# A change to a kernel

A Trainium2 kernel in raw Bass. Each change is traced through the code before it is run; then its result is given, and at the end why.

## The inputs

From the reference program:

~~~python
D_MODEL = 1024
BATCH = 1
SEQ = 256
DEPTH = 2
CHUNK = 64
Q_BLOCK = 128
N_A_LAYERS = DEPTH // 2
N_B_LAYERS = DEPTH - N_A_LAYERS
SSM_GROUP = 16
SSM_GROUPS = D_MODEL // SSM_GROUP
SSM_STATE = 64
DT_MIN = 0.001
DT_MAX = 0.1
N_HEADS = 16
QK_NOPE_DIM = 64
QK_ROPE_DIM = 32
V_HEAD_DIM = 64
Q_LORA_RANK = 256
KV_LORA_RANK = 256
ROPE_THETA = 10000.0
ATTN_SCALE = 1.0 / math.sqrt(QK_NOPE_DIM + QK_ROPE_DIM)
D_FF = ((8 * D_MODEL + 3 * 256 - 1) // (3 * 256)) * 256
EPS = 1e-6
DEPTH_2 = 1
N_META = 16
BLOCK_Q = 128
META_PAD = BLOCK_Q - N_META
ATTN_HEADS = 8
HEAD_DIM = 64
ATTN_WIDTH = ATTN_HEADS * HEAD_DIM
CONV_GROUPS = 8
CONV_WIDTH = 512
CONV_K = 3
D_FF_2 = 2816
NORM_EPS = 1e-6
IN_SPLITS = (ATTN_WIDTH, ATTN_WIDTH, ATTN_WIDTH, ATTN_HEADS,
             CONV_WIDTH, CONV_WIDTH, CONV_WIDTH, D_MODEL, D_MODEL)
IN_COLS = ATTN_WIDTH * 3 + ATTN_HEADS + CONV_WIDTH * 3 + D_MODEL * 2
_drawn_inputs = setup_inputs
def setup_inputs(seed=0):
    out = dict(first_inputs(seed))
    for name, value in second_inputs(seed + 1).items():
        if name != "x":
            out[name + "_2"] = value
    return out
def setup_inputs(seed=0):
    import zlib
    import numpy as np
    out = dict(_drawn_inputs(seed))
    spreads = {}
    factors = {'norm1_g': 8.0,
     'norm2_g': 4.294,
     's5_lam_re': 200.0,
     's5_log_dt': 2.708,
     's5_b_re': 3.537,
     's5_b_im': 3.44,
     's5_c_re': 3.438,
     's5_c_im': 3.49,
     's5_b_glu': 8.0,
     'kv_ada_b': 6.524,
     'kv_norm_g': 8.0,
     'kv_a_norm_g': 8.0,
     'k_nope_norm_g': 8.0,
     'k_rope_norm_g': 8.0,
     'mla_q_norm_g': 8.0,
     'mla_q_nope_norm_g': 8.0,
     'mla_q_rope_norm_g': 8.0,
     'b_forget_2': 95.088,
     'g_ffn2_post_2': 16.714,
     'meta_tokens_2': 6.545,
     'g_ffn1_pre_2': 8.0,
     'g_ffn1_post_2': 8.0,
     'g_mix_pre_2': 4.634,
     'g_mix_post_2': 7.512,
     'g_ffn2_pre_2': 3.071}
    for name, (base, spread) in spreads.items():
        noise = np.random.default_rng([zlib.crc32(name.encode()), seed]).standard_normal(out[name].shape)
        drawn = base * np.exp(spread * noise) if base else spread * noise
        out[name] = __import__('jax').numpy.asarray(drawn.astype(out[name].dtype))
    for name, factor in factors.items():
        out[name] = (out[name] * factor).astype(out[name].dtype)
    return out
~~~

## The kernel

This version passes the check below. Parts that the changes do not touch are left out, as marked.

~~~python
import math
import numpy as np
import concourse.bass as bass
from concourse import mybir
from contextlib import ExitStack
D = 1024
SEQ = 256
NMETA = 16
TALL = SEQ + NMETA
F = 2816
P = 128
KT = D // P
FT = F // P
# ... lines 14 to 17 left out
GROUPS, GCH, NST = 64, 16, 64
# ... lines 19 to 80 left out
def build(nc, A, out):
# ... lines 82 to 85 left out
    with ctx:
# ... lines 87 to 107 left out
        HH = sb("HH", [P, KT, TALL], f32r)
# ... lines 109 to 113 left out
        PARTS = sb("PARTS", [P, ARENA_F], f32r)
        PS = ctx.enter_context(nc.psum_tensor("PS", [P, 8, 512], fp32))
# ... lines 116 to 143 left out
        BPOW, _ = arena(at - 4 * 512, 4, PAIRS, GCH)
# ... lines 145 to 185 left out
        HIDH, at = arena(at, FT, TALL, area=PARTS)
# ... lines 187 to 195 left out
        HIDHP, HIDLP = (h.rearrange("p (j two) t -> p j two t", two=2) for h in (HIDH, HIDL))
# ... lines 197 to 209 left out
        CBH, at = arena(at, 4, SEQ, area=PARTS)
# ... lines 211 to 295 left out
        S = {n: sem(n) for n in names}
# ... lines 297 to 321 left out
        def _(sp):
            def take(u, dst, src, iteration=None, per=4):
# ... lines 324 to 326 left out
                sp.dma_start(dst, src).then_inc(w_loaded[u % SLOTS], 16)
# ... lines 328 to 339 left out
            while u < len(UNITS):
# ... lines 341 to 346 left out
                if u == SLOTS:
                    sp.wait_ge(S["vrow_zero"], 1)
                    for name, rows in VROWS:
                        src = A[name]
                        flat = src.rearrange(" ".join("abc"[:len(src.shape)]) + " -> (" + " ".join("abc"[:len(src.shape)]) + ")") \
                            if len(src.shape) > 1 else src
# ... lines 353 to 355 left out
                    for at, parts in ((VAT["q96"], ("mla_q_nope_norm_g", "mla_q_rope_norm_g")),
                                      (VAT["k96"], ("k_nope_norm_g", "k_rope_norm_g"))):
                        for name, c0, n in zip(parts, (0, NOPE), (NOPE, ROPE)):
                            src = A[name] if len(A[name].shape) == 2 else A[name].unsqueeze(0)
                            sp.dma_start(VROW[at % P:at % P + 1, 1, c0:c0 + n], src).then_inc(S["vrow_loaded"], 16)
# ... lines 361 to 453 left out
        def _(act):
# ... lines 455 to 472 left out
            def gained(n, gains, m0, m1):
                x, T = x_of(n), N_TOK[n]
                for m in range(m0, m1):
                    act.wait_ge(S["res_ready"], KT * NORM_IN[n] + m + 1)
                    nc.scalar.activation(HH[:, m, 0:T], x[:, m, :], ACT.Copy, scale=gains[:, m:m + 1]).then_inc(S["norm_hi"], 1)
# ... lines 478 to 489 left out
            def high(n, col=None):
                T = N_TOK[n]
                for m in range(KT):
                    act.wait_ge(S["norm_scaled"], KT * SCALED[n] + m + 1)
                    if col is None:
                        ins = nc.scalar.copy(HH[:, m, 0:T], SQ[:, m, 0:T])
                    else:
                        ins = nc.scalar.activation(HH[:, m, 0:T], SQ[:, m, 0:T], ACT.Identity,
# ... lines 498 to 578 left out
            def row_copy(s):
# ... lines 580 to 585 left out
                if ADA_FRONT <= s < ADA_FRONT + len(ADA_FFN0):
# ... lines 587 to 591 left out
                    src = PS[:, b:b + 2, SEQ:]
                else:
                    src = PS[:, 4, :].rearrange("p (h c) -> p h c", h=2)
                nc.scalar.copy(ROWS[:, s % 2, :].rearrange("p (h c) -> p h c", h=2), src).then_inc(S["row_copied"], 1)
            def c_compact():
                act.wait_ge(S["meta_used"], 1)
                act.wait_ge(S["ct_ready"], 1)
                for i, sign in enumerate((1.0, -1.0)):
                    for g in range(2):
                        rows = slice(64 * g, 64 * g + 64)
                        src = PS[rows, 2 * i:2 * i + 2, :].rearrange("p b (q g c) -> p (b q) g c", g=2, c=GCH)[:, :, g, :]
                        ins = nc.scalar.activation(CRE[rows, i, :, :], src, ACT.Copy, scale=sign)
                ins.then_inc(S["ct_used"], 1)
            def b_blocks(k):
# ... lines 606 to 609 left out
                for i in range(2):
                    if k is not None:
                        act.wait_ge(S["b_pow"], 2 * k + i + 1)
                    src = (BRAW if k is None else BPOW[:, 2 * (k % 2):2 * (k % 2) + 2, :, :])[:, i, :, :]
                    dst = BD[:, i, :, :] if k is None else BDK[:, k % 2, :].rearrange("p (i k c) -> p i k c", i=2, c=32)[:, i, :, :]
                    for g in range(2):
                        ins = nc.scalar.activation(dst[:, :, g * GCH:(g + 1) * GCH], src, ACT.Copy, scale=half[g])
# ... lines 617 to 624 left out
            def bt_out(k):
                for i in range(2):
                    act.wait_ge(S["bt_ready"], 2 * k + i + 1)
                    src = PS[:, 2 * i:2 * i + 2, :].rearrange("p b (k n) -> p (b k) n", n=P)
                    nc.scalar.copy(BT4[k][i], src).then_inc(S["bt_used"], 1)
# ... lines 630 to 632 left out
            def gelu(kt):
# ... lines 634 to 636 left out
                nc.scalar.copy(HH[:, kt, 0:SEQ], SQ[:, kt, 0:SEQ]).then_inc(S["gelu_hi"], 1)
# ... lines 638 to 756 left out
            nc.scalar.copy(HH[:, :, SEQ:SEQ + 2], MOD[:, 48 + ADA_SHIFT2:56 + ADA_SHIFT2].unsqueeze(2).broadcast_to([P, KT, 2]))\
# ... lines 758 to 793 left out
            for i in range(11):
# ... lines 795 to 815 left out
                if i == 4:
                    act.wait_ge(S["conv_raw"], 1)
                    nc.scalar.copy(CBH, SQ[:, 4:8, 0:SEQ]).then_inc(S["conv_hi"], 1)
# ... lines 819 to 823 left out
            for m in range(KT):
                act.wait_ge(S["mix_sum"], m + 1)
                nc.scalar.copy(HH[:, m, 0:SEQ], SQ[:, m, 0:SEQ]).then_inc(S["mix_hi"], 1)
# ... lines 827 to 841 left out
        def _(dve):
# ... lines 843 to 855 left out
            def low(n, gains, col=None):
                rstd(n)
                x, T = x_of(n), N_TOK[n]
                for m in range(KT + 2):
# ... lines 860 to 862 left out
                    if m >= 2:
                        k = m - 2
                        dve.wait_ge(S["norm_hi"], KT * IN_PARTS[n] + k + 1)
                        if col is None:
                            ins = V.tensor_tensor(HL[:, k, 0:T], SQ[:, k, 0:T], HH[:, k, 0:T].bitcast(fp32), SUB)
                        else:
                            ins = V.scalar_tensor_tensor(HL[:, k, 0:T], SQ[:, k, 0:T], MOD[:, col + k:col + k + 1],
                                                         HH[:, k, 0:T].bitcast(fp32), ADD, SUB)
                        ins.then_inc(S["h_ready"], 1)
            def rest(n, gains, m0, m1):
                x, T = x_of(n), N_TOK[n]
                for m in range(m0, m1):
                    dve.wait_ge(S["norm_hi"], KT * IN_PARTS[n] + m + 1)
                    V.scalar_tensor_tensor(HL[:, m, 0:T], x[:, m, :], gains[:, m:m + 1], HH[:, m, 0:T].bitcast(fp32), MUL, SUB)\
# ... lines 877 to 944 left out
                        V.tensor_copy(YB[:, m, 0:T], y).then_inc(S["res_ready"], 1)
# ... lines 946 to 965 left out
                        V.tensor_tensor(x[:, m - 1, :], x[:, m - 1, :], y[:, m - 1, :], ADD).then_inc(S["res_ready"], 1)
# ... lines 967 to 1004 left out
                V.tensor_copy(X[:, 2 * b:2 * b + 2, NMETA:], PS[:, b, :].rearrange("p (m t) -> p m t", m=2)).then_inc(S["res_ready"], 2)
# ... lines 1006 to 1119 left out
            for kt in range(KT):
                dve.wait_ge(S["gelu_hi"], kt + 1)
                V.tensor_tensor(HL[:, kt, 0:SEQ], SQ[:, kt, 0:SEQ], HH[:, kt, 0:SEQ].bitcast(fp32), SUB).then_inc(S["gelu_ready"], 1)
# ... lines 1123 to 1237 left out
            V.tensor_tensor(HL[:, :, SEQ:SEQ + 2], MOD[:, 48 + ADA_SHIFT2:56 + ADA_SHIFT2].unsqueeze(2).broadcast_to([P, KT, 2]),
                            HH[:, :, SEQ:SEQ + 2].bitcast(fp32), SUB)
# ... lines 1240 to 1320 left out
            for i in range(11):
# ... lines 1322 to 1340 left out
                w_lows("gates", i + 2)
                if i < HEADS2:
                    dve.wait_ge(S["s2_exp"], i + 1)
                    link(V.reciprocal(SMALL[:, b + 4:b + 6], SMALL[:, b + 4:b + 6]))
                    for qt, (at, keys) in enumerate(QT2):
                        v = SM2[:, n, at:at + keys]
                        ins = V.tensor_scalar(v, v, SMALL[:, b + 4 + qt:b + 5 + qt], None, MUL)
                    ins.then_inc(S["s2_prob"], 1)
                if i < 3:
                    for m in range(4):
                        w = vec("conv_w_2", 4 * i + m)
                        y = CC[:, m, 0:SEQ]
                        if i == 0:
                            ins = V.tensor_scalar(y, CU[:, m, 0:SEQ], w, None, MUL)
                        else:
                            ins = V.scalar_tensor_tensor(y, CU[:, m, i:i + SEQ], w, y, MUL, ADD)
                    link(ins)
                if i == 3:
                    V.tensor_tensor(SQ[:, 4:8, 0:SEQ], CB[:, :, :], CC[:, :, 0:SEQ], MUL).then_inc(S["conv_raw"], 1)
                if i >= 4 and i % 2 == 0:
                    heads2_low((i - 4) // 2)
                if i == 5:
                    dve.wait_ge(S["conv_hi"], 1)
                    V.tensor_tensor(CBL, SQ[:, 4:8, 0:SEQ], CBH.bitcast(fp32), SUB).then_inc(S["conv_ready"], 1)
            for c in range(2):
                dve.wait_ge(S["unit_done"], AT["attn_br"] + c + 1)
                dve.wait_ge(S["gate_ready"], 2)
                for m in range(4 * c, 4 * c + 7):
                    if m < 4 * c + 4:
                        g = GAT[:, m, :]
                        V.tensor_tensor(g, g, PS[:, m, 0:SEQ], MUL).then_inc(S["mix_part"], 1)
                    if 4 * c + 1 <= m < 4 * c + 5:
                        k = m - 1
                        dve.wait_ge(S["mix_part"], KT + k + 1)
                        V.tensor_tensor(SQ[:, k, 0:SEQ], GAT[:, k, :], GAT[:, KT + k, :], ADD).then_inc(S["mix_sum"], 1)
                    if m >= 4 * c + 3:
                        k = m - 3
                        dve.wait_ge(S["mix_hi"], k + 1)
                        V.tensor_tensor(HL[:, k, 0:SEQ], SQ[:, k, 0:SEQ], HH[:, k, 0:SEQ].bitcast(fp32), SUB)\
                            .then_inc(S["mix_ready"], 1)
                if c == 0:
                    w_lows("w_out", 1)
            w_lows("w_out", 2, 3)
            for m in range(KT):
                if m % 2 == 0:
                    dve.wait_ge(S["unit_done"], AT["w_out"] + m // 2 + 1)
                V.tensor_copy(YB[:, m, 0:SEQ], PS[:, m % 4, 0:SEQ]).then_inc(S["res_ready"], 1)
                if m == 5:
                    w_lows("ffn3", 0, 1)
            post(7, 1, 8, gains("g_ffn2_pre_2"))
            w_lows("ffn3", 2, 3)
            ffn(3)
            down_used(3)
            dve.wait_ge(S["row_std"], 1)
            dve.wait_ge(S["xo_copied"], 4)
            for b in range(4):
                a, c = b // 2, b % 2 * 512
                dve.wait_ge(S["yo_ready"], b + 1)
                V.scalar_tensor_tensor(OUTT[:, a, c:c + 512], PS[:, b, :], RSTD[:, a:a + 1], OUTT[:, a, c:c + 512], MUL, ADD)\
                    .then_inc(S["out_copied"], 1)
        @block.tensor
        def _(pe):
            def mm(o, lhsT, rhs, start, stop):
                return nc.tensor.matmul(o, lhsT, rhs, start=start, stop=stop)
            def loaded(u, i=None):
                n = 16 * (u // SLOTS + 1)
                pe.wait_ge(w_loaded[u % SLOTS], n if i is None else i * 16 + n)
            def stat(n):
                T = N_TOK[n]
                for m in range(KT):
                    pe.wait_ge(S["norm_sq"], KT * n + m + 1)
                    ins = mm(PS[:, STAT_BANK[n], 0:T], ones1024, SQ[:, m, 0:T], m == 0, m == KT - 1)
                ins.then_inc(S["norm_stat"], 1)
            def linear(u, banks, src, T, first=None, k0=0):
                loaded(u)
                _, kts, cols = UNITS[u]
                w = slot(u, kts, cols)
                for t, b in enumerate(banks):
                    for k in range(kts):
                        if first is not None and t == 0:
# ... lines 1421 to 1426 stand in the diff
            def mm3(o, w, x, start, stop):
                (wh, wl), (xh, xl) = w, x
                mm(o, wl, xh, start, False)
                mm(o, wh, xh, False, False)
                return mm(o, wh, xl, False, stop)
            def linear3(u, banks, src, T, first=None):
                split(u)
                _, kts, cols = UNITS[u]
                w = parts(u, kts, cols)
                for t, b in enumerate(banks):
                    for k in range(kts):
                        if first is not None and t == 0:
                            pe.wait_ge(S[first[0]], first[1] + k + 1)
                        ins = mm3(PS[:, b, 0:T] if isinstance(b, int) else b, [v[:, k, t * P:(t + 1) * P] for v in w],
                                  [v[:, k, 0:T] for v in src], k == 0, k == kts - 1)
                ins.then_inc(S["unit_done"], 1)
            def ada_rows(s):
                last = ADA_FRONT + len(ADA_FFN0)
                n = s - ADA_FRONT
                front = s < ADA_FRONT or s >= last
                if s >= 1:
                    pe.wait_ge(S["row_copied"], s if front else s - 1)
                for h in range(2):
                    if s < ADA_FRONT:
                        u = 2 * s + h
                        loaded(u)
                        w = slot(u, KT, 256)
                    else:
                        pe.wait_ge(ada_loaded[h], 16 * (n + 1))
                        w = (ADW if n < len(ADA_FFN0) else ADWM)[:, h, :].rearrange("p (k c) -> p k c", c=256)
                    b, c0 = (4, h * 256) if front else (4 * ((n + 1) % 2) + 2 + h, SEQ)
                    for k in range(KT):
                        g = slice(32 * (k % 4), 32 * (k % 4) + 32)
                        ins = mm(PS[g, b, c0:c0 + 256], CACT[:, k:k + 1].broadcast_to([P, 32]), w[:, k, :], k < 4, k >= 4)
                    if s < ADA_FRONT:
                        ins.then_inc(S["unit_done"], 1)
                    elif h == 1:
                        ins.then_inc(S["ada_rows"], 1)
            def ada_cols(s):
                last = ADA_FRONT + len(ADA_FFN0)
                b, at = (7, 4 * s) if s < ADA_FRONT else (5, 4 * (s - last)) if s >= last else (4 * ((s - ADA_FRONT) % 2) + 2, 0)
                pe.wait_ge(S["row_copied"], s + 1)
                if s >= 4:
                    pe.wait_ge(S["ada_used"], 1)
                for m in range(4):
                    ins = mm(PS[:, b, at + m:at + m + 1], ROWS[:, s % 2, m * P:(m + 1) * P], CN[:, C_SEL:C_SEL + 1], True, True)
                ins.then_inc(S["ada_cols"], 1)
            def outer(u, src, T, first, sides):
                split(u + sides[-1])
                w = [parts(v, KT, 256) for v in (u, u + 1)]
                for k in range(KT):
                    pe.wait_ge(S["h_ready"], first + k + 1)
                    for side in sides:
                        for t in range(2):
                            ins = mm3(PS[:, 2 * side + t, 0:T], [v[:, k, t * P:(t + 1) * P] for v in w[side]],
                                      [v[:, k, 0:T] for v in src], k == 0, k == KT - 1)
                        if k == KT - 1:
                            ins.then_inc(S["unit_done"], 1)
            def ffn(f):
                T, u0, hb = FFN_TOK[f], AT[FFNS[f]], MT * f
                TM = T + 2 if f == 1 else T
                def gate_up(j, q, p, i=None, first=None):
                    if not (isinstance(j, int) and j < 2):
                        if f == 0:
                            pe.wait_ge(S["hid_ready"], j + (hb - 1))
                        else:
                            pe.wait_ge(S["up_read"], j + (hb - MT - 1))
                    step = ADA_FRONT + q - 1 if f == 0 and q >= 1 else None
                    if step is not None:
                        ada_rows(step)
                        if q >= 2:
                            ada_cols(step - 1)
                    for side in range(2):
                        u = u0 + 2 * q + side
                        split(u, i)
                        if side == 1 and step is not None:
                            pe.wait_ge(S["row_copied"], step + 1)
                        if f >= 1 and isinstance(j, int) and j == 1 and side == 1:
                            pe.wait_ge(S["norm_std"], FFN_NORM[f] + 1)
                        w = parts(u, KT, 256)
                        for t in range(2):
                            for k in range(KT):
                                if first is not None and side == 0 and t == 0:
                                    pe.wait_ge(S["h_ready"], first + k + 1)
                                ins = mm3(PS[:, 4 * p + 2 * side + t, 0:TM], [v[:, k, t * P:(t + 1) * P] for v in w],
                                          [v[:, k, 0:TM] for v in (HH, HL)], k == 0, k == KT - 1)
# ... lines 1513 to 1515 left out
                else:
                    if f == 1:
                        pe.wait_ge(S["res_ready"], KT * R_WO + 6)
                    if f == 3:
                        outer(u0, (HH, HL), TM, KT * FFN_H[f], (0, 1))
                    else:
                        outer(u0, (HH, HL), TM, KT * FFN_H[f], (0,))
                        outer(u0, (HH, HL), TM, KT * FFN_H[f], (1,))
# ... lines 1524 to 1538 left out
                def down(c, i, h):
# ... lines 1540 to 1542 left out
                    for t in range(2):
                        for k in range(k0, k1):
                            ins = mm3(PS[:, 4 + 2 * (c % 2) + t, 0:T], [v[:, k - k0, t * P:(t + 1) * P] for v in w],
                                      [v[:, k, 0:T] for v in (HIDH, HIDL)], k == 0, k == FT - 1)
# ... lines 1547 to 1575 left out
            def token_major(m0, m1):
# ... lines 1577 to 1584 left out
                for m in range(m0, m1):
                    pe.wait_ge(S["norm_sq"], KT * 9 + m + 1)
                    for a in range(2):
                        ins = mm(PS[:, STAT_BANK[9] + a, SEQ:SEQ + 1], SQ[:, m, a * P:(a + 1) * P], ones1024[:, 0:1], m == 0, m == KT - 1)
# ... lines 1589 to 1625 left out
            def bt_of(k):
                for i in range(2):
# ... lines 1628 to 1632 left out
                    for kt in range(KT):
                        src = BDK[:, k % 2, (i * KT + kt) * P:(i * KT + kt + 1) * P]
                        ins = nc.tensor.transpose(PS[:, 2 * i + kt // 4, (kt % 4) * P:(kt % 4 + 1) * P], src, ident)
# ... lines 1636 to 1645 left out
            def b_u(kt):
# ... lines 1647 to 1651 left out
                for a in range(2):
                    for t in range(CHUNK):
                        for q in range(4):
# ... lines 1655 to 1657 left out
                            ins = mm(PS[:, q, at:at + NCH], BT4[CHUNK - 1 - t][a][rows, kt, :], u, t == 0, t == CHUNK - 1)
                ins.then_inc(S["bu_ready"], 1)
            def taps(d):
                pe.wait_ge(S["bd_zero"], 1)
                pe.wait_ge(S["ct_exp"], d + 1)
                if d == 0:
# ... lines 1664 to 1666 left out
                    for b in (5, 6):
                        mm(PS[:, b, :], CN[:, C_MASK + P:C_MASK + 2 * P], CN[:, C_ID:C_ID + 512], True, True)
                else:
                    pe.wait_ge(S["k_used"], d)
                for kt in range(KT):
                    for i in range(2):
                        for q in range(4):
                            rows = slice(32 * q, 32 * q + 32)
                            c0 = kt % 4 * P + 32 * q
                            ins = mm(PS[rows, 5 + kt // 4, c0:c0 + 32], BD[:, i, 4 * kt + q, :], CT4[d][i][:, kt, rows], i == 0, i == 1)
                ins.then_inc(S["k_ready"], 1)
            def y_of(kt):
# ... lines 1679 to 1684 left out
                for d in range(CHUNK):
                    mm(y[:, :, d:], KW4[d][:, kt, :], u[:, :, 0:CHUNK - d], d == 0, False)
                for t in range(CHUNK):
                    for i in range(2):
                        for q in range(4):
                            rows = slice(32 * q, 32 * q + 32)
                            ins = mm(y[rows, 1:, t], CT4[t][i][:, kt, rows], PC2[kt % 4][:, q, i, 0:NCH - 1], False,
# ... lines 1692 to 1706 left out
            for c in range(4):
                if c >= 2:
                    pe.wait_ge(S["sig_ready"], 2 * (c - 1))
                linear3(AT["glu"] + c, [2 * (c % 2), 2 * (c % 2) + 1], (HH, HL), SEQ, first=("gelu_ready", 0) if c == 0 else None)
# ... lines 1711 to 1716 left out
            for b, (c0, n) in enumerate(((0, P), (P, P), (192, QK1))):
                for k in range(KT):
# ... lines 1719 to 1722 left out
                    ins = mm(PS[0:n, b, 0:SEQ], w[:, k, c0:c0 + n], HK[:, k, :], k == 0, k == KT - 1)
# ... lines 1724 to 1726 left out
            for i, (b, c0) in enumerate(((0, 0), (3, SEQ))):
                for k in range(2):
                    mm(PS[:, 5, c0:c0 + SEQ], ones256, SQ[:, b + k, 0:SEQ], k == 0, k == 1)
            mm(PS[0:QK1, 6, 0:SEQ], blk[0:QK1, 0:QK1], SQ[0:QK1, 2, 0:SEQ], True, True).then_inc(S["kv_stat"], 1)
            pe.wait_ge(S["kv_norm"], 1)
            mm(PS[0:QK1, 7, 0:SEQ], rot[0:QK1, 0:QK1], KR[0:QK1, 0, :], True, True).then_inc(S["kr_rot"], 1)
            def project(s):
# ... lines 1734 to 1738 left out
                cols, per, rows, src = (1024, 128, NOPE, CKV) if kv else (768, QK1, QK1, QA)
                w = slot(u, 2, cols)
                if s >= 2:
                    pe.wait_ge(S["hp_raw"], s - 1)
                for j in range(2):
                    c0 = (2 * i + j) * per
                    for k in range(2):
                        ins = mm(PS[0:rows, s % 2, j * SEQ:(j + 1) * SEQ], w[:, k, c0:c0 + rows], src[:, k, :], k == 0, k == 1)
                if kv and i == 3:
                    ins.then_inc(S["hp_proj"], 1)
                    heads = w.rearrange("p k (h c) -> p k h c", c=128)
                    if c == 0:
                        pe.wait_ge(S["kr_done"], 1)
                    else:
                        pe.wait_ge(S["v_copied"], 2)
                    for tt in range(2):
                        for k in range(2):
                            ins = mm(PS[:, 6 + tt, :], CKV[:, k, tt * P:(tt + 1) * P], heads[:, k, :, NOPE:], k == 0, k == 1)
                    ins.then_inc(S["unit_done"], 1)
                elif i == 3:
                    ins.then_inc(S["unit_done"], 1)
                else:
                    ins.then_inc(S["hp_proj"], 1)
            def mean_square(s):
                rows = NOPE if s < 8 else QK1
                pe.wait_ge(S["hp_sq"], s + 1)
                if s >= 2:
                    pe.wait_ge(S["hp_ln"], s - 1)
                mm(PS[0:rows, 2 + s % 2, :], blk[0:rows, 0:rows], SQH[0:rows, s % 2, :], True, True).then_inc(S["hp_stat"], 1)
            for s in range(17):
                if s < 16:
                    project(s)
                if s >= 1:
                    mean_square(s - 1)
                step = ADA_FRONT + len(ADA_FFN0) + s // 2
                if s % 2:
                    ada_rows(step)
                if s % 2 == 0 and s >= 2:
                    ada_cols(step - 1)
            def rotate(s1):
                pe.wait_ge(S["hp_scaled"], 8 + s1 + 1)
                if s1 >= 1:
                    pe.wait_ge(S["rope_used"], s1)
                mm(PS[0:QK1, 6, :], rot[0:QK1, 0:QK1], QH[0:QK1, 2 * s1:2 * s1 + 2, :].rearrange("p a t -> p (a t)"),
                   True, True).then_inc(S["hp_rot"], 1)
            pe.wait_ge(S["v_copied"], 4)
            rotate(0)
            rotate(1)
            for h in range(HEADS1 + 3):
                if h % 2 == 0 and h // 2 + 2 < HEADS1 // 2:
                    rotate(h // 2 + 2)
                if h < HEADS1:
                    pe.wait_ge(S["hp_done"], h // 2 + 1)
                    if h >= 3:
                        pe.wait_ge(S["s_sb"], h - 2)
                    mm(PS[:, S_BANK[h % 3], 0:P], QH[0:QK1, h, 0:P], KH[0:QK1, h, 0:P], True, True)
                    mm(PS[:, S_BANK[h % 3], P:3 * P], QH[0:QK1, h, P:], KH[0:QK1, h, :], True, True).then_inc(S["s_ready"], 1)
                if 2 <= h <= HEADS1 + 1:
                    g = h - 2
                    pe.wait_ge(S["prob_ready"], g + 1)
                    if g >= 2:
                        pe.wait_ge(S["pt_copied"], g - 1)
                    for c in range(3):
                        ins = nc.tensor.transpose(PS[:, 2 + g % 2, c * P:(c + 1) * P], SM1[:, g % 3, c * P:(c + 1) * P], ident)
                    ins.then_inc(S["pt_ready"], 1)
                if h >= 3:
                    g = h - 3
                    pe.wait_ge(S["pt_copied"], g + 1)
                    if g == 0:
                        pe.wait_ge(S["ada_used"], 2)
                    if g >= 4:
                        pe.wait_ge(S["o_copied"], g // 2 - 1)
                    r = slice(64 * (g % 2), 64 * (g % 2) + 64)
                    o = 4 + g // 2 % 2
                    mm(PS[r, o, 0:SEQ], VT[:, 0, g * VDIM:(g + 1) * VDIM], PT1[:, g % 2, 0:SEQ], True, False)
                    mm(PS[r, o, P:SEQ], VT[:, 1, g * VDIM:(g + 1) * VDIM], PT1[:, g % 2, SEQ:], False, True).then_inc(S["o_ready"], 1)
            pe.wait_ge(S["rope_used"], 8)
            pe.wait_ge(S["s_sb"], HEADS1)
            for c in range(4):
                linear3(AT["wo"] + c, [(6 + 2 * c) % 8, (7 + 2 * c) % 8], (OAH, OAL), SEQ, first=("o_copied", 0) if c == 0 else None)
# ... lines 1819 to 1824 stand in the diff
            stat(6)
            linear3(AT["k2"], [4, 5], (HH, HL), TALL)
            pe.wait_ge(S["norm_std"], 7)
            linear3(AT["k2"] + 1, [6, 7], (HH, HL), TALL)
            pe.wait_ge(S["qk_copied"], 2)
            for tt, (t0, n) in enumerate(KEYS):
                ins = nc.tensor.transpose(PS[0:n, 3, 400 + tt:401 + tt], RSTD[0:1, t0:t0 + n], ident[0:1, 0:1])
            ins.then_inc(S["rc_ready"], 1)
            for c in range(2):
                u = AT["v2"] + c
                split(u)
                w = parts(u, KT, 256)
                for tt, (t0, n) in enumerate(KEYS):
                    for k in range(KT):
                        ins = mm3(PS[0:n, tt, c * 256:(c + 1) * 256], [v[:, k, t0:t0 + n] for v in (HH, HL)],
                                  [v[:, k, :] for v in w], k == 0, k == KT - 1)
                ins.then_inc(S["unit_done"], 1)
            u = AT["f2"]
            pe.wait_ge(S["rc_copied"], 1)
            split(u)
            w = parts(u, KT, HEADS2)
            for k in range(KT):
                ins = mm3(PS[0:HEADS2, 3, 0:TALL], [v[:, k, :] for v in w], [v[:, k, :] for v in (HH, HL)], k == 0, k == KT - 1)
            ins.then_inc(S["unit_done"], 1)
            pe.wait_ge(S["qk_copied"], 4)
            for i in range(6):
                if i >= 2:
                    pe.wait_ge(S["c_copied"], i - 1)
                linear3(AT["cin"] + i, [4 + 2 * (i % 2), 5 + 2 * (i % 2)], own if i < 2 else conv, SEQ if i < 2 else TCONV)
                if i == 2:
                    pe.wait_ge(S["v2_copied"], 3)
                    pe.wait_ge(S["f_ready"], 1)
                    for qt in range(2):
                        t0 = NMETA + qt * P
                        ins = nc.tensor.transpose(PS[:, 3, qt * HEADS2:(qt + 1) * HEADS2], FROW[0:HEADS2, 5, t0:t0 + P],
                                                  ident[0:HEADS2, 0:HEADS2])
                    ins.then_inc(S["fq_ready"], 1)
                if i >= 2:
                    for h in (2 * i - 4, 2 * i - 3):
                        if h >= 2:
                            pe.wait_ge(S["fb_copied"], h - 1)
                        mm(PS[:, h % 2, 0:TALL], ident[0:HEADS2, h:h + 1].broadcast_to([HEADS2, P]), FROW[0:HEADS2, 5, :], True, True)\
                            .then_inc(S["fb_ready"], 1)
            def scores(h):
                p, m = h % 2, h // 2
                r = slice(64 * p, 64 * p + 64)
                if h >= 2:
                    pe.wait_ge(S["s2_sb"], h - 1)
                for qt, (at, keys) in enumerate(QT2):
                    ins = mm(PS[:, p, at:at + keys], Q2[r, m, qt * P:(qt + 1) * P], K2[r, m, 0:keys], True, True)
                ins.then_inc(S["s2_ready"], 1)
            def turn(g):
                pe.wait_ge(S["s2_prob"], g + 1)
                if g >= 1:
                    pe.wait_ge(S["pt2_copied"], g)
                for kt, qt, bank, c0 in ((0, 0, 2, 0), (0, 1, 2, P), (1, 1, 2, 2 * P), (2, 0, 3, 0), (2, 1, 3, P)):
                    k0, keys = KEYS[kt]
                    at = QT2[qt][0] + k0
                    ins = nc.tensor.transpose(PS[0:keys, bank, c0:c0 + P], SM2[:, g % 3, at:at + keys], ident)
                ins.then_inc(S["pt2_ready"], 1)
            def values(g):
                p = g % 2
                pe.wait_ge(S["pt2_copied"], g + 1)
                if p == 0 and g >= 2:
                    pe.wait_ge(S["o2_copied"], g // 2)
                r = slice(64 * p, 64 * p + 64)
                d = slice(g * DH2, (g + 1) * DH2)
                mm(PS[r, 4, 0:SEQ], V2[:, 0, d], PT2[:, p, 0:SEQ], True, False)
                mm(PS[r, 4, P:SEQ], V2[:, 1, d], PT2[:, p, SEQ:SEQ + P], False, False)
                mm(PS[r, 4, 0:SEQ], V2[0:NMETA, 2, d], PT2[0:NMETA, p, 384:640], False, True).then_inc(S["o2_ready"], 1)
            pe.wait_ge(S["fb_copied"], HEADS2)
            pe.wait_ge(S["u_ready"], 1)
            for i in range(11):
                if i < HEADS2:
                    scores(i)
                if 2 <= i <= HEADS2 + 1:
                    turn(i - 2)
                if i >= 3:
                    values(i - 3)
                if i == 1:
                    pe.wait_ge(S["u_ready"], 2)
                if i < 8:
                    if i >= 2:
                        pe.wait_ge(S["gat_scaled"], i - 1)
                    linear3(AT["gates"] + i, [PS[:, 5 + i % 2, t * SEQ:(t + 1) * SEQ] for t in range(2)], own, SEQ)
                elif i < 10:
                    c = i - 8
                    if c == 0:
                        pe.wait_ge(S["conv_ready"], 1)
                        pe.wait_ge(S["gat_scaled"], 7)
                    else:
                        pe.wait_ge(S["gat_scaled"], 8)
                        pe.wait_ge(S["mix_part"], 2)
                    linear3(AT["conv_br"] + c, CONV_OUT[4 * c:4 * c + 4], (CBH, CBL), SEQ)
            u = AT["attn_br"]
            split(u)
            w = parts(u, 4, 512)
            for k in range(4):
                pe.wait_ge(S["o2_copied"], k + 1)
                for t in range(4):
                    ins = mm3(PS[:, t, 0:SEQ], [v[:, k, t * P:(t + 1) * P] for v in w], [v[:, k, :] for v in (O2H, O2L)], k == 0, k == 3)
            ins.then_inc(S["unit_done"], 1)
            pe.wait_ge(S["mix_part"], KT)
            linear3(u + 1, list(range(4, 8)), (O2H, O2L), SEQ)
            pe.wait_ge(S["mix_part"], KT + 4)
            for c in range(4):
                if c >= 2:
# ... lines 1932 to 1937 stand in the diff
        "s5_b_glu", "kv_ada_w", "kv_ada_b", "kv_norm_g", "w_kv_a", "kv_a_norm_g", "w_kv_b", "k_nope_norm_g",
        "k_rope_norm_g", "mla_w_dq", "mla_q_norm_g", "mla_w_uq", "mla_q_nope_norm_g", "mla_q_rope_norm_g",
        "mla_w_o", "meta_tokens_2", "w_in_2", "b_forget_2", "conv_w_2", "w_attn_branch_2", "w_conv_branch_2",
        "w_out_2", "g_ffn1_pre_2", "g_ffn1_post_2", "w_ffn1_in_2", "w_ffn1_out_2", "g_mix_pre_2", "g_mix_post_2",
        "g_ffn2_pre_2", "g_ffn2_post_2", "w_ffn2_in_2", "w_ffn2_out_2"]
def kernel(**inputs):
    import concourse.bacc as _bacc
    from concourse import mybir as _mybir
    from concourse.bass_utils import run_bass_kernel_spmd as _run
    nc = _bacc.Bacc("TRN2", target_bir_lowering=False, num_devices=1)
    arrays, aps = {}, {}
    def give(name, a):
        a = np.ascontiguousarray(a)
        arrays[f"in_{name}"] = a
        aps[name] = nc.dram_tensor(f"in_{name}", a.shape, _mybir.dt.from_np(a.dtype), kind="ExternalInput").ap()
    for name in _INS:
        give(name, inputs[name])
    give("consts", constants())
    out = nc.dram_tensor("out", (1, SEQ, D), _mybir.dt.float32, kind="ExternalOutput").ap()
    build(nc, aps, out)
    return _run(nc, [arrays], core_ids=[0]).results[0]["out"]
~~~

## The check

Each version is built for the chip and then run in the instruction-level simulator with its race detector on. The run must end, and the outputs must be finite and agree with the reference within bounds. A version can fail by a data race, a semaphore race, a deadlock, NaN or inf, wrong values, a read of memory that it has not written, or a refusal by the build. The simulator fills memory that was never written with NaN and refuses most reads of bytes that still belong to an earlier tile. The race detector takes semaphore waits and drains, with what follows from them, as order. Queue order serves between TensorE's matmuls and transposes, except in the row-tile case below; on another engine it does not order a compute instruction's write after an earlier compute instruction's read, whatever the distance. It also counts as data races, when nothing orders them, two engines on one PSUM bank and 32-partition quadrant, reads included; two matmuls from different row tiles of one tiling mode into one bank and quadrant; and two Pool instructions in which different Q7 cores both read or both write the same 16 partitions, the cores being counted from each operand's start partition. A wait on an engine's compute instruction covers its earlier compute instructions. Most reads of SBUF or PSUM bytes last written under another tensor's name are refused, padding included.

## Change 1, to the kernel above

~~~diff
--- before.py
+++ after.py
@@ -1421,6 +1421,9 @@
                             pe.wait_ge(S[first[0]], first[1] + k + 1)
                         ins = mm(PS[:, b, 0:T], w[:, k, t * P:(t + 1) * P], src[:, k, 0:T], k == 0, k == kts - 1)
                 ins.then_inc(S["unit_done"], 1)
+            def keep_busy(n, src):
+                for k in range(n):
+                    mm(PS[:, 7, 0:SEQ], src[:, k % 4, 0:P], src[:, k % 4, 0:SEQ], True, True)
             def split(u, i=None, per=4):
                 n = SPLIT_AT[u] + 1
                 pe.wait_ge(S["w_lo"], n if i is None else i * per + n)
@@ -1819,6 +1822,7 @@
             ffn(1)
             ffn(2)
             stat(5)
+            keep_busy(30, HIDH)
             own = tuple(h[:, :, NMETA:] for h in (HH, HL))
             conv = tuple(h[:, :, CONV_FROM:] for h in (HH, HL))
             outer(AT["q2"], own, SEQ, KT * 5, (0, 1))
@@ -1932,6 +1936,7 @@
                     pe.wait_ge(S["res_ready"], KT * R_YM + 2 * (c - 1))
                 linear3(AT["w_out"] + c, [2 * (c % 2), 2 * (c % 2) + 1], (HH, HL), SEQ, first=("mix_ready", 0) if c == 0 else None)
             stat(7)
+            keep_busy(30, CBH)
             ffn(3)
 _INS = ["x", "c", "positions", "ada_w", "ada_b", "norm1_g", "norm2_g", "ffn_w_gate", "ffn_w_up", "ffn_w_down",
         "s5_lam_re", "s5_lam_im", "s5_log_dt", "s5_b_re", "s5_b_im", "s5_c_re", "s5_c_im", "s5_d", "s5_w_glu",
~~~

### Trace

1. Hunk by hunk.
- Hunk 1 defines `keep_busy(n, src)`: n matmuls into `PS[:, 7, 0:SEQ]`, stationary `src[:, k % 4, 0:P]`, moving `src[:, k % 4, 0:SEQ]`, start and stop both True, with no wait and no increment.
- Hunk 2 calls it 30 times on `HIDH`, between `stat(5)` and `outer(AT["q2"], ...)`.
- Hunk 3 calls it 30 times on `CBH`, between `stat(7)` and `ffn(3)`.

2. Operand legality. `HIDH` is `arena(at, FT, TALL, area=PARTS)`, so [128, 22, 272] f32r; `CBH` is [128, 4, 256]. Trip k=0 takes block 0, k=15 block 3, k=29 block 1, all inside four blocks. Stationary is 128x128, moving 128x256, output 256 fp32 = 1024 bytes of a 2 KiB bank. The passing code already feeds both buffers to `mm3` as f32r moving operands. Here they are stationary too, which is the same dtype on both sides. Legal by size and memory.

3. Are the bytes written? For `HIDH`, `down` in `ffn(2)` multiplies all blocks `v[:, k, 0:T]` for k up to FT, ahead of the new matmuls on the same queue, so the waits for those writes (partly in left-out lines) stand before. FFN_TOK[2] is not printed. The last call's k2 work covers TALL tokens, and any T of at least 256 covers the read. For `CBH`, ACT does `nc.scalar.copy(CBH, ...)` with `conv_hi`, DVE waits `conv_hi` and raises `conv_ready`, and the PE waits `conv_ready` 1 before `conv_br`. That orders the read.

4. Are the bytes overwritten while being read? Writes of `HIDH` in `ffn(3)` need gate and up results, hence PE instructions behind `keep_busy`; a wait on them covers the earlier ones. The same holds for Q2, K2 and similar values made from q2 or later matmuls. A zero fill or weight part placed over these bytes and gated only on an older `unit_done` would race; the arena offsets and such writers are left out, so this cannot be settled. `w_lows("ffn3", 0, 1)` runs near the second call, but the printed lines do not put its target over CBH.

5. Earlier users of bank 7, first call. `down` writes `4 + 2 * (c % 2) + t`: c=0 gives 4,5, c=1 gives 6,7, c=3 gives 6,7 again. Is the last reading finished? The new matmuls follow `stat(5)`, whose last trip waits `norm_sq` 5*8+8 = 48. Squares of y follow the copy `V.tensor_copy(YB[:, m, 0:T], y).then_inc(S["res_ready"], 1)`; the exact chain is partly left out, but the printed increment gives the copy as producer. With that chain the reading of bank 7 is over.

6. Is STAT_BANK[5] equal to 7? That would let 30 start=True matmuls destroy a statistic with no wait. The tuple is left out. A constraint is available: stat(5)'s first matmul waits only `norm_sq` 41, that is m=0, when the copies of m=4..7 out of banks 4 to 7 may still run. A statistic in 4 to 7 would then collide with those reads. The version before passes, so 5's statistic sits in 0 to 3.

7. Bank 7, second call. `attn_br` part two writes banks 4..7; DVE reads `PS[:, m, 0:SEQ]` at m=7 and raises `mix_part`, then mix_sum, mix_hi, `mix_ready` 8. The w_out c=0 `linear3` waits `mix_ready` k+1 up to 8, so that reading is over. w_out itself uses banks 0 to 3.

8. STAT_BANK[7]: the same reasoning, with w_out in banks 0..3 and copies `PS[:, m % 4, 0:SEQ]` still running at m=4..7, puts this statistic in 4 to 7. Bank 7 is one of four possible values and the printed lines do not exclude it. If it were 7, ScalarE's or VectorE's reading would meet the new writes unordered.

9. Later users. `k2+1` writes [6, 7] with start=True after `norm_std` 7; `ffn(3)` reaches 6,7 through `gate_up` with p=1 likewise. stat(6) or stat(8) may write bank 7 behind `keep_busy` in PE order, each opening with m == 0 as start. Nothing is left open in the bank, and `first_mm` clears only bits. No semaphore count changes, so no wait is starved. The dummy results are never read.

10. Weighing. Nothing printed fails. The riskiest access is the second call's bank 7 against STAT_BANK[7], closed for data by `mix_ready` but for the statistic only by an unprinted tuple; the arena overlap is next. If it fails, a data race is met first. The forecast is a pass.

Verdict before the run: it passes the check (chance of passing: 66 in 100).

### Result

The version passed the check. It also gave the right result on a Trainium2 chip.

## Why change 1 passed

A near version failed with a data race:

~~~text
RaceCondition: Single-core race (core 0)
WRITE(HH) without proper synchronization with prior op READ(HH) which is PE instruction #8499, but this WRITE is only synchronized with PE instructions through #8470.
Prior Instruction I-11787 :  PE Matmult out=[dt.float32@PS_set+3584:[[4096, 128], [1, 256]]] in=[dt.float32r@HH_set:[[2176, 128], [1, 256]], dt.float32r@HH_set:[[2176, 128], [1, 128]]] start_tensor_calc=True stop_tensor_calc=True tile_size=(128, 128) tile_position=(0, 0) 
[cut]
~~~

From that version to this one:

~~~diff
--- before.py
+++ after.py
@@ -1937,5 +1937,5 @@
                 linear3(AT["w_out"] + c, [2 * (c % 2), 2 * (c % 2) + 1], (HH, HL), SEQ, first=("mix_ready", 0) if c == 0 else None)
             stat(7)
-            keep_busy(30, HH)
+            keep_busy(30, CBH)
             ffn(3)
 _INS = ["x", "c", "positions", "ada_w", "ada_b", "norm1_g", "norm2_g", "ffn_w_gate", "ffn_w_up", "ffn_w_down",
~~~

`keep_busy` carries no wait and no increment, so an engine overwriting its source learns of the reads only through a later PE instruction. Source choice is what keeps the second call right: `keep_busy(30, CBH)`.

The near version read `HH` there. Its message names a PE Matmult with output at `PS_set+3584`, which is 7 x 512, bank 7, reading `HH` block 0. If #8470 is the last matmul of `stat(7)`, #8499 is trip k=28, a block 0 trip. The unnamed writer is likely ACT's `activation(HH[:, m, 0:T], x[:, m, :], ...)` in `gained`, for the input of `ffn(3)`. It waits on `res_ready`, which `post(7, 1, 8, ...)` likely raises from `stat(7)`'s statistic. That chain ends before the dummies. The rule, the message's: a write needs an order after the prior read.

`CBH`'s printed writer is `nc.scalar.copy(CBH, ...)` at `i == 4`. Its order before the dummies runs through `conv_hi`, `conv_ready` and the PE's `pe.wait_ge(S["conv_ready"], 1)`. No later printed line writes `CBH` by name; its arena neighbours are left out. The first call reads `HIDH`, whose next values in `ffn(3)` need gate and up matmuls queued behind it.

The trace in hindsight. Step 4 came closest: it asked who overwrites the source during the reads, and for `HIDH` closed it by PE work queued behind the dummies. For `CBH` it left the arena open, and step 10 ranked the statistic's bank above this, so the real risk was reached only in part.

One false step: step 3, "The last call's k2 work covers TALL tokens". That `linear3` reads `(HH, HL)`, so it shows nothing about `HIDH`; the `down` matmuls it names do read `HIDH`.

Steps 4, 5, 6 and 8 rested on left-out lines: the arena offsets, the `YB` and `norm_sq` chain, and `STAT_BANK`. The pass settles for the simulator that neither statistic conflicts in bank 7 and that no unordered write meets either source.

To carry over. When filler matmuls without an increment are queued after a statistic, check who next writes their source and whether that writer waits on PE work behind the filler or only on the statistic before it.
